# A change to a kernel

A Trainium2 kernel in Tile. Each change is traced through the code before it is run; then its result is given, and at the end why.

## The inputs

From the reference program:

~~~python
D_MODEL = 1024
BATCH = 1
SEQ = 1024
DEPTH = 2
DEC_BATCH = 8
DEC_SEQ = 1
PAST_LEN = 8192
PAGE_SIZE = 128
N_A_LAYERS = (DEPTH + 1) // 2
N_C_LAYERS = DEPTH // 2
A_HEADS = 4
A_DK = 128
A_DV = 128
A_KW = A_HEADS * A_DK
A_WIDTH = A_HEADS * A_DV
A_CHUNK = 32
B_WIDTH = D_MODEL - A_WIDTH
SC_WIDTH = 3
EVEN_SPLITS = (A_KW, 2 * A_KW, 2 * A_KW + A_WIDTH, 2 * A_KW + 2 * A_WIDTH,
               2 * A_KW + 2 * A_WIDTH + B_WIDTH, 2 * A_KW + 2 * A_WIDTH + 2 * B_WIDTH)
IN_EVEN = 2 * A_KW + 2 * A_WIDTH + 3 * B_WIDTH
M_INNER = 2 * D_MODEL
M_HEADDIM = 64
M_HEADS = M_INNER // M_HEADDIM
M_STATE = 128
M_GROUPS = 4
M_HPG = M_HEADS // M_GROUPS
M_CONV = 4
M_CHUNK = 64
M_GN = M_GROUPS * M_STATE
M_CONV_DIM = M_INNER + 2 * M_GN
IN_ODD = M_INNER + M_CONV_DIM + M_HEADS
D_FF = 4 * D_MODEL
EPS = 1e-6
kernel_name = 'hybrid_hgrn2_shortconv_ssd_step'
~~~

The reference program's inputs, by name, type and shape:

~~~text
x_prompt: float32 [1, 1024, 1024]
x_sample: float32 [8, 1, 1024]
c_prompt: float32 [1, 1024]
c_sample: float32 [8, 1024]
state_hgrn: float32 [1, 8, 4, 128, 128]
state_shortconv: float32 [1, 8, 2, 512]
state_ssm: float32 [1, 8, 32, 64, 128]
state_mconv: float32 [1, 8, 3, 3072]
ada_w: float32 [2, 1024, 6144]
ada_b: float32 [2, 6144]
norm_mix: float32 [2, 1024]
norm_mlp: float32 [2, 1024]
norm_final: float32 [1024]
w_in_even: float32 [1, 1024, 3584]
hgrn_lb: float32 [2, 512]
hgrn_gnorm: float32 [1, 128]
sc_w: float32 [1, 3, 512]
w_out_even: float32 [1, 1024, 1024]
w_in_odd: float32 [1, 1024, 5152]
mconv_w: float32 [1, 4, 3072]
mconv_b: float32 [1, 3072]
dt_bias: float32 [1, 32]
a_log: float32 [1, 32]
d_skip: float32 [1, 32]
m_norm: float32 [1, 2048]
w_out_odd: float32 [1, 2048, 1024]
mlp_w1: float32 [2, 1024, 4096]
mlp_w2: float32 [2, 4096, 1024]
~~~

## The kernel

This version passes the check below. Parts that the changes do not touch are left out, as marked.

~~~python
from contextlib import ExitStack
import concourse.bass as bass
import concourse.tile as tile
from concourse import mybir
from concourse._compat import with_exitstack
F32 = mybir.dt.float32
F32R = mybir.dt.float32r
BF16 = mybir.dt.bfloat16
I32 = mybir.dt.int32
AF = mybir.ActivationFunctionType
ALU = mybir.AluOpType
P = 128
D = 1024
KT = 8
T = 1024
NS = 8
TT = T + NS
EPS = 1e-6
NFF = 32
BLK = ((0, 256, 256), (256, 264, 256), (520, 512, 512), (0, 520, 512))
# ... lines 21 to 26 left out
N2, N3E, N3O, N3M = 8, 14, 6, 8
# ... lines 28 to 39 left out
def unit_order():
# ... lines 41 to 45 left out
    for l in range(2):
        if l == 1:
            o += odd_order()
        for c in range(NFF // 4):
            o += [(f"w1{l}", 4 * c + j) for j in range(4)] + [(f"w2{l}", 4 * c + j) for j in range(4)]
# ... lines 51 to 53 left out
    z = lambda i: [("o", 4 * (i % 4) + m) for m in range(4)]
    out = lambda i: [("oo", 4 * (i % 4) + m) for m in range(4)]
    o = [("dt", 0)] + bcx(0)
    for i in range(8):
        if i == 3:
            o += z(3) + out(2) + [("dt", 0)] + bcx(4)
        else:
            o += (bcx(i + 1) if i < 7 else []) + z(i) + (out(i - 1) if i else [])
    return o + out(7)
HX = TT // 2
# ... lines 64 to 73 stand in the diff
    o = []
    units = unit_order()
# ... lines 76 to 82 stand in the diff
class Background:
    def __init__(self):
        self.gens = []
        self.width, self.rate, self.due = 2, 1.0, 0.0
    def add(self, g, first=False):
        self.gens.insert(0 if first else len(self.gens), g)
        return g
    def step(self, g):
        if next(g, self) is self:
            self.gens.remove(g)
    def tick(self, n=1):
        self.due += n * self.rate
        while self.due >= 1.0:
# ... lines 96 to 98 left out
    def drain(self, *which):
        for g in which:
            while g in self.gens:
                self.step(g if self.width == 1 else self.gens[0])
@with_exitstack
def kernel_body(ctx: ExitStack, tc: tile.TileContext, A: dict):
    nc = tc.nc
    V, S, PE = nc.vector, nc.scalar, nc.tensor
    cst = ctx.enter_context(tc.tile_pool(name="cst", bufs=1))
    big = ctx.enter_context(tc.tile_pool(name="big", bufs=1))
    wp = ctx.enter_context(tc.tile_pool(name="wp", bufs=1))
    tp = ctx.enter_context(tc.tile_pool(name="tp", bufs=1))
    dr = ctx.enter_context(tc.tile_pool(name="dr", bufs=1, space=bass.MemoryType.DRAM))
    class Phase:
# ... lines 113 to 125 stand in the diff
    def t3(w=W2, dt=F32):
        t = ph.pool.tile([P, W2], dt, name="t3", tag="t3", bufs=ph.n3)
        return t[:, :w]
    def sm(w):
# ... lines 130 to 151 stand in the diff
    ct = cst.tile([P, KT, 32], F32, name="ct")
    dma(ct, A["cT"])
    dma(cv, A["cvec"])
    dma(cm, A["cmat"])
    def vec(name, i=0, w=1):
        o = _V[name][0]
        return cv[:, o + i:o + i + w]
    ident = cm[:, 0:128]
    cmask = cm[:, 128:256]
    dmask = cm[:, 256:384].bitcast(I32)
# ... lines 162 to 169 left out
    def new_x(dt=F32):
        return big.tile([P, KT, TT], dt, name="x", tag="x")
    x = new_x()
    table = [None]
    def act(out, in_, func, **kw):
        if func in (AF.Exp, AF.Ln):
            if table[0] != "le":
                tc.keep_in_program_order(S.preload_act_table_set("natural_log_exp_and_others"))
                table[0] = "le"
        elif func in (AF.Sigmoid, AF.Silu):
            table[0] = func
# ... lines 181 to 187 stand in the diff
            if todo:
                i, k = todo.pop(0)
                rs = [alloc(512) for _ in range(4)]
                for j, raw in enumerate(rs):
                    dma(raw, A["ada"][i + j][:, k * 512:k * 512 + 512])
                raws.append(rs)
        load()
# ... lines 195 to 205 stand in the diff
            pm = psm()
            for q in range(4):
                PE.transpose(pm[:, q * P:q * P + P], st[:, q * P:q * P + P], ident)
            i0 = 48 * l + 16 * g
            V.tensor_add(mod[:, i0:i0 + 16, :].rearrange("p (j q) b -> p j q b", q=4),
                         pm.rearrange("p (q j b) -> p j q b", q=4, j=4)[:, :, :, 0:9],
                         vec("adab", i0, 16).rearrange("p (j q) -> p j q", q=4).unsqueeze(3)
                         .broadcast_to([P, 4, 4, 9]))
            yield
    ada = [iter(())]
    def ada_steps(n):
        for _ in range(n):
            next(ada[0], None)
    def mi(l, comp):
        return l * 48 + comp * 8
    def make_amod(l, comp, nname, a=None, ks=slice(0, KT)):
        if a is None:
            a = cst.tile([P, KT, 9], F32, name="am", tag="am", bufs=2)
        i, n = mi(l, comp) + ks.start, ks.stop - ks.start
# ... lines 225 to 228 left out
    WIDX = {}
    for u in unit_order():
        if u not in WIDX:
            WIDX[u] = len(WIDX)
    wpos = [0]
    units = []
    limit = [0]
    def load_unit(kind, idx):
        raw = wp.tile([P, 1024], F32, name="raw", tag="raw", bufs=2)
        dma(raw, A["W"][WIDX[(kind, idx)]])
# ... lines 239 to 260 stand in the diff
            r[q] = t3(512)
            V.tensor_add(r[q], *((a11, a21) if q == 7 else (a12, s2)))
        return r.pop(q)
    def prep(kind, idx):
        pool, sfx, n = wp, "", 3
        if ph.extra_w:
            ph.nw += 1
            if ph.nw % (3 + ph.extra_w) < ph.extra_w:
                pool, sfx, n = ph.pool, "x", ph.extra_w
        if (kind[:2], idx) == ("w2", NFF - 1):
            t = big.tile([P, 4160], F32R, name="wx", tag="hB", bufs=2)
            hi, lo = t[:, 0:1024], t[:, 1024:2048]
            raw = load_unit(kind, idx)
            S.copy(hi, raw)
            V.tensor_sub(lo, raw, hi.bitcast(F32))
            return hi, lo
# ... lines 277 to 284 stand in the diff
            return hi, lo
        raw = load_unit(kind, idx)
        S.copy(hi, raw)
        V.tensor_sub(lo, raw, hi.bitcast(F32))
        return hi, lo
    def need(kind, idx):
# ... lines 291 to 297 stand in the diff
        return u
    def mm3(pt, trip, first=True, last=True):
        n = len(trip)
        for i, (wh, wl, xh, xl) in enumerate(trip):
            PE.matmul(pt, wh, xh, start=first and i == 0, stop=False)
            PE.matmul(pt, wh, xl, start=False, stop=False)
            PE.matmul(pt, wl, xh, start=False, stop=last and i == n - 1)
    def new_h(hf, tag=None):
        n = HALF_N[hf]
        tag = tag or ("hA", "hB")[hf]
        hh = big.tile([P, KT, n], F32R, name="hh", tag=tag, bufs=2, padded_shape=[P, KT, 520])
        hl = big.tile([P, KT, n], F32R, name="hl", tag=tag, bufs=2, padded_shape=[P, KT, 520])
# ... lines 310 to 315 left out
    def h_trip(unit, b, ks=range(KT)):
        hi, lo = unit
        return [(hi[:, k * P:k * P + P], lo[:, k * P:k * P + P]) + hsl(k, b) for k in ks]
    def gemm_h(unit, b):
        pt = pg()[:, :BLK[b][1]]
        mm3(pt, h_trip(unit, b))
        return pt
    def rms(sq, n):
        out = []
        for o, w in ((0, n),) if n <= 512 else ((0, 256), (256, n - 256)):
            pt = psm()
            PE.matmul(pt[:, :w], ones, sq[:, o:o + w], start=True, stop=True)
            out.append((o, w, pt))
        return out
    def newton(pts, n, cnt, l=None):
        l = t2(n) if l is None else l
        v = t2(n)
# ... lines 333 to 336 left out
        q = t2(n)
        S.activation(q, l, AF.Square)
        V.tensor_mul(q, q, v)
        V.scalar_tensor_tensor(l, q, 3.0, l, op0=ALU.subtract, op1=ALU.mult)
        return l
    class Norm:
        def __init__(self, b):
            self.b, self.acc, self.prev = b, None, None
        def add(self, m):
            s, n, _ = BLK[self.b]
            if self.acc is None:
                self.acc = t2(n)
                S.activation(self.acc, x[:, m, s:s + n], AF.Square)
            else:
                q = t2(n)
                S.activation(q, x[:, m, s:s + n], AF.Square)
                V.tensor_add(self.acc, self.acc, q)
        def rstd(self, r=None):
            s, n, _ = BLK[self.b]
            return newton(rms(self.acc, n), n, D, r)
        def finish(self, am, shi):
            for _ in self.finish_gen(am, shi):
                pass
        def finish_gen(self, am, shi, r=None):
            s, n, npr = BLK[self.b]
            if r is None:
# ... lines 363 to 365 left out
            for k in range(KT):
                q = t2(npr)
                V.scalar_tensor_tensor(q, x[:, k, s:s + npr], am[:, k, 0:1], r[:, :npr], op0=ALU.mult, op1=ALU.mult)
                hs = hh[:, k, o:o + npr]
                S.activation(hs, q, AF.Identity, bias=mod[:, shi + k, 0:1])
                V.scalar_tensor_tensor(hl[:, k, o:o + npr], q, mod[:, shi + k, 0:1], hs.bitcast(F32),
# ... lines 372 to 374 left out
            if npr < n:
                q = sm(64).rearrange("p (k b) -> p k b", b=NS)
                V.tensor_mul(q, x[:, :, 512:520], r[:, npr:n].unsqueeze(1).broadcast_to([P, KT, NS]))
                V.tensor_mul(q, q, am[:, :, 1:9])
                V.tensor_add(q, q, mod[:, shi:shi + 8, 1:9])
                hs = hh[:, :, o + npr:o + n]
                S.copy(hs, q)
                V.tensor_sub(hl[:, :, o + npr:o + n], q, hs.bitcast(F32))
    class Resid:
        def __init__(self, gi):
            self.gi = gi
            self.acc = tp.tile([P, KT, NS], F32, name="racc", tag="racc", bufs=2)
            V.memset(self.acc, 0.0)
        def add(self, m, b, pt):
            s, n, npr = BLK[b]
            V.scalar_tensor_tensor(x[:, m, s:s + npr], pt[:, :npr], mod[:, self.gi + m, 0:1], x[:, m, s:s + npr],
                                   op0=ALU.mult, op1=ALU.add)
            if npr < n:
                V.tensor_add(self.acc[:, m, :], pt[:, npr:n], self.acc[:, m, :])
        def fin_sample(self, m):
            V.tensor_mul(self.acc[:, m, :], self.acc[:, m, :], mod[:, self.gi + m, 1:9])
            V.tensor_add(x[:, m, 512:520], x[:, m, 512:520], self.acc[:, m, :])
    def out_tile(ws, srcs, res, m, b):
        n = BLK[b][1]
        pt = pg()
        mm3(pt[:, :n], [w + s(b) for w, s in zip(ws, srcs)])
        res.add(m, b, pt[:, :n])
    def out_seq(ws, srcs, res):
        seq = [(m, b) for m in range(KT) for b in range(3)]
        seq[:6] = [(0, 0), (0, 1), (1, 0), (1, 1), (0, 2), (1, 2)]
        for i, (m, b) in enumerate(seq):
            out_tile(ws(m), srcs, res, m, b)
            if i % 2:
                bg.tick()
    def late(nm, gen):
        for m in range(KT):
# ... lines 411 to 416 stand in the diff
            nm = Norm(g) if last(g) else None
            for m in range(KT):
                for b in GRP[g]:
                    out_tile(ws(m), srcs, res, m, b)
                if 1 in GRP[g]:
                    res.fin_sample(m)
                if nm and g not in lazy:
                    nm.add(m)
                if g != 0 or m == 1:
                    bg.tick()
            if nm:
                gen = last(g)(nm)
                hgen[g] = bg.add(late(nm, gen) if g in lazy else gen)
    def rows(units):
        return lambda m: [(hi[:, m * P:m * P + P], lo[:, m * P:m * P + P]) for hi, lo in units]
# ... lines 432 to 434 left out
    FW = 1040
    def new_ff():
        return (ph.pool.tile([P, FW], F32R, name="ffh", tag="ffh", bufs=ph.nff),
                ph.pool.tile([P, FW], F32R, name="ffl", tag="ffl", bufs=ph.nff))
    def ff_src(ff):
        return lambda b: (ff[0][:, BLK[b][0]:BLK[b][0] + BLK[b][1]], ff[1][:, BLK[b][0]:BLK[b][0] + BLK[b][1]])
    def split_to(hi, lo, src):
        S.copy(hi, src)
        V.tensor_sub(lo, src, hi.bitcast(F32))
    M = {}
    xd = dr.tile([P, KT, TT], F32, name="xd")
    def spill(b):
        s, n, _ = BLK[b]
        for k in range(0, KT, 2):
            dma_aux(xd[:, k:k + 2, s:s + n], x[:, k:k + 2, s:s + n])
    def mlp_norm(nm, am, shi, r=None):
        b = nm.b
        s, n, npr = BLK[b]
        if b == 3:
            M["B1"] = [big.tile([P, KT, HX], F32R, name="hh", tag="hA", bufs=2, padded_shape=[P, KT, 520])
                       for _ in range(2)]
        if r is None:
            r = nm.rstd()
            yield
        if npr < n:
            q = x[:, :, 512:520]
            V.tensor_mul(q, q, r[:, npr:n].unsqueeze(1).broadcast_to([P, KT, NS]))
            V.tensor_mul(q, q, am[:, :, 1:9])
            V.tensor_add(q, q, mod[:, shi:shi + 8, 1:9])
        for k in range(KT):
# ... lines 465 to 467 left out
            if b == 3:
                split_to(M["B1"][0][:, k], M["B1"][1][:, k], x[:, k, 0:HX])
            if k % 2:
                yield
    def mlp_sums():
        hs = lambda k, i: x[:, k, i * HX:i * HX + HX]
        Q = [big.tile([P, KT, HX], F32R, name="hh", tag="hB", bufs=2, padded_shape=[P, KT, 520]) for _ in range(2)]
        R = [ph.pool.tile([P, KT, HX], F32R, name="hr", tag="hr", bufs=2, padded_shape=[P, KT, 520]) for _ in range(2)]
        B1 = M["B1"]
        M["Q"], M["R"] = Q, R
        M[1] = [(B1[0][:, k], B1[1][:, k]) for k in range(4)]
        M[2] = [(B1[0][:, 4 + k], B1[1][:, 4 + k]) for k in range(4)]
        M[3] = [(Q[0][:, k], Q[1][:, k]) for k in range(4)]
        M[7] = [(Q[0][:, 4 + k], Q[1][:, 4 + k]) for k in range(4)]
        M[5] = [(R[0][:, k], R[1][:, k]) for k in range(4)]
        M[6] = [(R[0][:, 4 + k], R[1][:, 4 + k]) for k in range(4)]
        yield
        h2 = lambda k, i: x[:, k:k + 2, i * HX:i * HX + HX]
        o2 = lambda t, k: (t[0][:, k:k + 2], t[1][:, k:k + 2])
        for k in (0, 2):
            V.tensor_sub(h2(k, 1), h2(4 + k, 1), h2(k, 1))
            V.tensor_add(h2(k, 0), h2(k, 0), h2(k, 1))
            split_to(*o2(R, 4 + k), h2(k, 0))
            yield
# ... lines 492 to 497 stand in the diff
            split_to(*o2(R, k), h2(4 + k, 1))
            yield
        ts = [t2(HX) for _ in range(4)]
        for k in range(4):
            V.tensor_sub(ts[k], hs(k, 0), hs(4 + k, 0))
        yield
        X = M["X"] = new_x(F32R)
        M[4] = [(X[:, k, 0:HX], X[:, k, HX:TT]) for k in range(4)]
        for k in range(4):
# ... lines 507 to 513 stand in the diff
        v2 = lambda a: a.rearrange("p (a t) -> p a t", a=2)
        saved, keep, U = {}, {}, {}
        stage = [0]
        def ff_out(m, half, src, sign):
            r = src
            S.activation(r, r, AF.Relu, scale=sign)
            S.activation(r, r, AF.Square)
            if stage[0] is None:
                hi, lo = t2(HX, F32R), t2(HX, F32R)
                split_to(hi, lo, r)
                for i, a in enumerate((hi, lo)):
                    dma_aux(fd[m][:, i, half * HX:half * HX + HX], a)
            else:
                k = 4 + stage[0] % 4
                stage[0] += 1
                hi, lo = (M["X"][:, k, i * HX:i * HX + HX] for i in range(2))
                split_to(hi, lo, r)
                dma_aux(fd[m][:, :, half * HX:half * HX + HX], v2(M["X"][:, k]))
        def product(w, q, pt):
            o, (hi, lo) = w
            for hb in range(2):
                c = slice(hb * HX // 2, (hb + 1) * HX // 2)
                mm3(pt[:, hb, 0:HX // 2], [(hi[:, o + k * P:o + k * P + P], lo[:, o + k * P:o + k * P + P],
                                            M[q][k][0][:, c], M[q][k][1][:, c]) for k in range(4)])
        def load_ff(c):
# ... lines 539 to 556 stand in the diff
                sums = bg.add(mlp_sums())
# ... lines 558 to 614 stand in the diff
                    ws = quads({j: need(f"w2{l}", 4 * c + j)})
                    for m in (2 * j, 2 * j + 1):
                        for b in range(3):
                            out_tile(ws(m), srcs, res, m, b)
                            bg.tick()
            else:
                out_last(quads([need(f"w2{l}", 4 * c + j) for j in range(4)]), srcs, res, lorder, last)
    lbt = cst.tile([P, 4], F32, name="lbt")
    lbo = cst.tile([P, 4], F32, name="lbo")
    def hgrn_consts():
# ... lines 625 to 642 left out
    def hgrn_gen(h, hf, st, carry, ff):
# ... lines 644 to 646 left out
        f = st.pop("f")
        V.tensor_scalar(f, f, lbo[:, h:h + 1], lbt[:, h:h + 1], op0=ALU.mult, op1=ALU.add)
        k = t3(n)
# ... lines 650 to 656 left out
        V.tensor_tensor_scan(B, scanm, B, 0.0, op0=ALU.mult, op1=ALU.add)
# ... lines 658 to 665 left out
        o = t3(n)
        dm = o[:, :512]
        V.tensor_sub(v8(dm), B8, B8[:, :, 31:32].broadcast_to([P, 8, 64]))
        kd = t3(512)
        act(kd, dm, AF.Exp, scale=-1.0)
        ge = t3(512)
# ... lines 672 to 674 left out
        xx = t3(512)
# ... lines 676 to 680 left out
        q = st.pop("q")
        q4 = v4(q[:, :512])
        if hf == 0:
            qs = sm(8)
            V.tensor_copy(qs, q[:, 512:520])
# ... lines 686 to 691 left out
        at = k[:, :512]
# ... lines 693 to 695 left out
        pa = psm()
# ... lines 697 to 700 left out
        px = psm()
        for sb in range(4):
            PE.matmul(px[0:64, sb * 64:sb * 64 + 64], x4[:, sb, 0:64], x4[:, sb, 64:P], start=True, stop=True)
        S.copy(at4[0:64, :, 64:P], px[0:64, 0:256].rearrange("p (a t) -> p a t", t=64))
        yield
        while "v" not in st:
            yield
        vt = st.pop("v")
        pt = psm()
        for sb in range(4):
            PE.transpose(pt[:, sb * P:sb * P + P], vt[:, sb * P:sb * P + P], ident)
        if hf == 0:
            vd = dr.tile([NS, P], F32, name="vd", tag="vd", bufs=2)
            dma(vd.rearrange("b p -> p b"), vt[:, 512:520])
        vn = vt[:, :512]
        S.copy(vn, pt)
        pt = psm()
# ... lines 718 to 720 left out
        S.copy(kn, pt)
        yield
        pd = psm()
        for sb in range(4):
            PE.matmul(pd[:, sb * P:sb * P + P], kn[:, sb * P:sb * P + P], vn[:, sb * P:sb * P + P],
                      start=True, stop=True)
        Ss = []
        Sh = t3(512)
        yield
        for sb in range(4):
            Ss.append(carry.get("S"))
            Sn = Sh[:, sb * P:sb * P + P]
            if Ss[-1] is None:
                V.tensor_copy(Sn, pd[:, 0:P])
            else:
                V.scalar_tensor_tensor(Sn, Ss[-1], dec[:, sb:sb + 1], pd[:, sb * P:sb * P + P],
# ... lines 737 to 740 left out
        if hf == 0:
            vb = [t2(512), t2(512)]
# ... lines 743 to 745 left out
        po = psm()
        for sb in range(4):
            c = slice(sb * P, sb * P + P)
            PE.matmul(po[:, c], vn[:, c], at[:, c], start=True, stop=Ss[sb] is None)
            if Ss[sb] is not None:
                PE.matmul(po[:, c], Ss[sb], B[:, c], start=False, stop=True)
        S.copy(o[:, :512], po)
        yield
        if hf == 0:
            stts = []
            for qq in range(2):
                stt = t2(512)
# ... lines 758 to 764 left out
                stts.append(stt)
                yield
            pq = psm()
            for b in range(NS):
                PE.matmul(pq[:, b:b + 1], stts[b // 4][:, (b % 4) * P:(b % 4) * P + P], qs[:, b:b + 1],
# ... lines 770 to 772 left out
            S.copy(o[:, 512:520], pq[:, 0:8])
        while "g" not in st:
            yield
        g = st.pop("g")
        t0 = 520 * hf
        sq = t2(n)
# ... lines 779 to 784 left out
        V.scalar_tensor_tensor(r, r, gnh, g, op0=ALU.mult, op1=ALU.mult)
        yield
        split_to(ff[0][:, t0:t0 + n], ff[1][:, t0:t0 + n], r)
    def head(h, ff):
        carry = {}
        gens = []
        for hf in range(2):
            st = {}
            if hf and h == 0:
                bg.drain(hgen.pop(2))
            def evac(name, func):
                st["new" + name] = t3(HALF_N[hf])
                def ev(b, o, n, pt):
                    d = st["new" + name][:, o:o + n]
                    if func is None:
                        S.copy(d, pt)
# ... lines 801 to 804 left out
                    if b != 0:
                        st[name] = st.pop("new" + name)
                return ev
            def run(name, kind_idx, func):
                u = need(*kind_idx)
                unit_gemm(u, HALF_BLKS[hf], evac(name, func))
            if h == 0 and hf == 0:
                us = [need("e", h), need("e", 4 + h)]
                evs = [evac("q", None), evac("f", AF.Sigmoid)]
                pts = [(i, b, pg()[:, :BLK[b][1]]) for i in range(2) for b in range(2)]
                for ks in (range(4), range(4, KT)):
# ... lines 816 to 823 left out
            gens.append(bg.add(hgrn_gen(h, hf, st, carry, ff)))
# ... lines 825 to 827 left out
    def conv_uv(j):
        cgs = [t3(HALF_N[hf]) for hf in range(2)]
        w = lambda tap: vec("scw", tap * 4 + j)
        def ev_c(b, o, n, pt):
            S.copy(cgs[HALF[b]][:, o:o + n], pt)
        unit_gemm(need("e", 20 + j), (0, 1, 2), ev_c)
        us, outs = {}, []
        def ev_h(b, o, n, pt):
            hf = HALF[b]
            if hf not in us:
                us[hf] = t3(HALF_N[hf] + 2)
# ... lines 839 to 858 left out
            outs.append(c)
        unit_gemm(need("e", 24 + j), (0, 1, 2), ev_h)
# ... lines 861 to 868 left out
    def even_mixer(res, last):
# ... lines 870 to 877 left out
        bg.drain(*g01)
        out_seq(rows([need("eo", 0), need("eo", 1)]), [ff_src(f) for f in fa], res)
# ... lines 880 to 882 left out
        bg.drain(*g23)
        out_seq(rows([need("eo", 2), need("eo", 3)]), [ff_src(f) for f in fb], res)
        fa = [new_ff(), new_ff()]
        unit_gemm(need("e", 16), (0, 1, 2), conv_gate(c0, fa[0]))
        unit_gemm(need("e", 17), (0, 1, 2), conv_gate(c1, fa[1]))
        c0 = conv_uv(2)
        c1 = conv_uv(3)
        out_seq(rows([need("eo", 4), need("eo", 5)]), [ff_src(f) for f in fa], res)
        fa = [new_ff(), new_ff()]
        u0, u1 = need("e", 18), need("e", 19)
# ... lines 893 to 895 left out
        bg.width = 1
        out_last(rows([need("eo", 6), need("eo", 7)]), [ff_src(f) for f in fa], res, (3, 2), last, (2,))
# ... lines 898 to 903 left out
    def dtile(w=136):
        t = ph.pool.tile([P, 136], F32, name="dtr", tag="dtr", bufs=4)
        return t[:, :w]
    def odd_dt(hf, o):
        u = need("dt", 0)
        nt = 128 if hf else 136
        raw = dtile(nt)
        hs3 = ph.pool.tile([P, 4, P], F32, name="hs3", tag="hs3", bufs=2)
        def ev(b, oo, n, pt):
            r0 = OFF[b] // P
            for rr in range(BLK[b][2] // P):
                r = r0 + rr
                S.activation(raw[32 * r:32 * r + 32, 0:P], pt[32 * r:32 * r + 32, rr * P:rr * P + P], AF.Identity,
                             bias=vec("dtb")[32 * r:32 * r + 32])
            if b == 1:
                S.activation(raw[:, P:nt], pt[:, 256:264], AF.Identity, bias=vec("dtb"))
        unit_gemm(u, HALF_BLKS[hf], ev)
        e, q, z = dtile(nt), dtile(nt), dtile(nt)
        S.activation(e, raw, AF.Abs)
        act(e, e, AF.Exp, scale=-1.0)
        V.tensor_scalar(q, e, 2.0, None, op0=ALU.add)
# ... lines 925 to 930 left out
        V.scalar_tensor_tensor(q, q, 1.0, z, op0=ALU.add, op1=ALU.mult)
        V.tensor_scalar(q, q, 2.0, None, op0=ALU.mult)
        dtt = z
        V.scalar_tensor_tensor(dtt, raw, 0.0, q, op0=ALU.max, op1=ALU.add)
        da = e
        V.tensor_scalar(da, dtt, na, None, op0=ALU.mult)
        cs = raw
        V.tensor_tensor_scan(cs[:, 0:P], ones, da[:, 0:P], 0.0, op0=ALU.mult, op1=ALU.add)
        csd = dr.tile([P, P], F32, name="csd", tag="csd", bufs=2)
# ... lines 940 to 942 left out
        esd = dr.tile([P, P], F32, name="esd", tag="esd", bufs=2)
        dma(esd, ecs)
        cdd = dr.tile([P, 1], F32, name="cdd", tag="cdd", bufs=2)
# ... lines 946 to 951 left out
        if hf == 0:
# ... lines 953 to 957 left out
            o.dts = ph.pool.tile([P, 2, 16, NS], F32, name="dts")
# ... lines 959 to 962 left out
        def rest():
            yield
            yield
            pt = psm()
# ... lines 967 to 971 left out
        return bg.add(rest())
    def odd_conv(hf, t, unit, dst):
        n = HALF_N[hf]
        raw = t3(n + 3)
# ... lines 976 to 978 left out
        if hf == 0:
            V.memset(raw[:, 0:3], 0.0)
        else:
            V.tensor_copy(raw[:, 0:3], halo[:, t, :])
        def ev(b, o, nb, pt):
            S.copy(raw[:, 3 + o:3 + o + nb], pt)
# ... lines 985 to 987 left out
            for tap in (2, 1, 0):
                V.scalar_tensor_tensor(acc[:, 0:512], raw[:, tap:tap + 512], w(tap), acc[:, 0:512],
# ... lines 990 to 994 left out
        V.tensor_copy(halo[:, t, :], raw[:, 512:515])
        if hf == 0:
            V.tensor_copy(mxs[:, t, :], raw[:, 515:523])
    def odd_bcx(hf, g, o, before):
# ... lines 999 to 1002 left out
        for i in range(6):
            if i == 2:
                before()
            odd_conv(hf, ts[i], need("o", 16 + ts[i]), dst[i])
            silus.append(dst[i])
# ... lines 1008 to 1012 left out
    def odd_ssd(hf, g, o):
# ... lines 1014 to 1020 left out
        def load(r):
            hs = 32 * r + 8 * g
            Rs = []
            for q in range(2):
                R = t2(512)
                dma(R, o.csd[hs + 4 * q:hs + 4 * q + 4].rearrange("(o h) t -> o (h t)", o=1).broadcast_to([P, 512]))
                Rs.append(R)
            return Rs
        def load_e(r):
            hs = 32 * r + 8 * g
            if hf == 0 and r == 0:
                return None
            E = t2(512)
            for hh in range(2):
                ev = o.esd[hs:hs + 8].rearrange("(m h) t -> h m t", h=2)[hh:hh + 1]
# ... lines 1036 to 1038 left out
        pb = psm()
        for r in range(4):
            PE.transpose(pb[:, r * P:r * P + P], Bt[:, r * P:r * P + P], ident)
        Bn = t3(512)
        S.copy(Bn, pb)
        pc = psm()
# ... lines 1045 to 1047 left out
        cb = t3(512)
        V.tensor_mul(a4(cb), a4(pc), cmask.unsqueeze(1).broadcast_to([P, 4, P]))
        Rs = load(0)
        yield
        for r in range(4):
            c = slice(r * P, r * P + P)
            hs = 32 * r + 8 * g
            first = hf == 0 and r == 0
            nat8 = lambda i: o.nat[:, i, hs:hs + 8].unsqueeze(2).broadcast_to([P, 8, 64])
            px = psm()
            for m in range(4):
                PE.transpose(px[:, m * P:m * P + P], xt[m][:, c], ident)
            for q, R in enumerate(Rs):
                for hh in range(4):
                    S.activation(R[:, hh * P:hh * P + P], R[:, hh * P:hh * P + P], AF.Relu,
                                 bias=o.nat[:, 1, hs + 4 * q + hh:hs + 4 * q + hh + 1], scale=-1.0)
                act(R, R, AF.Exp, scale=-1.0)
            xd = t2(512)
            V.tensor_mul(v8(xd), v8(px), nat8(0))
            xw = t2(512)
            V.tensor_mul(v8(xw), v8(xd), nat8(2))
            for R in Rs:
                V.tensor_mul(a4(R), a4(R), cb[:, c].unsqueeze(1).broadcast_to([P, 4, P]))
# ... lines 1071 to 1073 left out
            yd = psm()
# ... lines 1075 to 1079 left out
            if not first:
                yo = psm()
                for m in range(4):
                    PE.matmul(yo[:, m * P:m * P + P], St[:, m * P:m * P + P], Ct[:, c], start=True, stop=True)
            dS = psm()
            PE.matmul(dS, Bn[:, c], xw, start=True, stop=True)
            if r < 3:
                Rs = load(r + 1)
# ... lines 1088 to 1091 left out
            else:
                V.tensor_mul(v8(St), v8(St), o.cd[:, hs:hs + 8].unsqueeze(2).broadcast_to([P, 8, 64]))
# ... lines 1094 to 1102 left out
    def alternate(*gs):
        gs = list(gs)
        while gs:
            for g in list(gs):
                if next(g, None_) is None_:
# ... lines 1108 to 1111 left out
    def odd_sample(g, o):
        par = 4 * (g % 2)
        ds = []
        for i in range(2):
            d = dr.tile([NS, P], F32, name="bcd", tag="bcd", bufs=4)
            dma(d.rearrange("b p -> p b"), o.bcz[:, par + i, 512:520])
            ds.append(d)
        yield
        yield
        dx = tp.tile([P, 4, 16], F32, name="dx", tag="dx", bufs=2)
        for q in range(2):
            bc = []
            for i in range(2):
                t = t3(512)
                dma(t, ds[i][4 * q:4 * q + 4].rearrange("(o b) p -> o (b p)", o=1).broadcast_to([P, 512]))
                bc.append(t)
            for m in range(4):
# ... lines 1129 to 1132 left out
                stt = t2(512)
# ... lines 1134 to 1147 left out
    def odd_z(hf, g, o):
        par = 4 * (g % 2)
        n = HALF_N[hf]
        for m in range(4):
            z = o.bcz[:, (2, 3, 6, 7)[m], 0:n]
            def ev(b, oo, nb, pt):
                S.copy(z[:, oo:oo + nb], pt)
            unit_gemm(need("o", 4 * g + m), HALF_BLKS[hf], ev)
            silus.append(z)
    def odd_norm(hf, g, o, srcs, spare=False):
# ... lines 1158 to 1160 left out
        for m in range(4):
            y = o.xy[:, par + m, 0:n]
            V.tensor_mul(y, y, o.bcz[:, (2, 3, 6, 7)[m], 0:n])
            q = t2(n)
            S.activation(q, y, AF.Square)
            if acc is None:
# ... lines 1167 to 1175 left out
        if spare:
            fs = [(t3(512, F32R), t2(512, F32R)) for _ in range(4)]
# ... lines 1178 to 1180 left out
        for m in range(4):
# ... lines 1182 to 1188 left out
            def src(b, f=f, f0=f0):
# ... lines 1190 to 1192 left out
            srcs.append(src)
            if m == 1:
                yield
    def odd_mixer(res, norm_half, last):
        nonlocal halo, mst, mxs
        halo = ph.pool.tile([P, 24, 3], F32, name="halo")
        mst = ph.pool.tile([P, 3, 24, NS], F32, name="mst")
        mxs = ph.pool.tile([P, 24, NS], F32, name="mxs")
# ... lines 1201 to 1206 left out
        Sp = ph.pool.tile([P, 4, 512], F32, name="ssd_state")
        o.S = [Sp[:, g] for g in range(4)]
        o.xy = big.tile([P, 8, 520], F32, name="xy", tag="hB", bufs=2)
        o.bcz = big.tile([P, 8, 520], F32, name="bcz", tag="hB", bufs=2)
        oh = [o, Odd()]
        oh[1].__dict__.update(o.__dict__)
        srcs = [[] for _ in range(8)]
        ssd, ng = [None] * 8, [None] * 8
        def bcx(i):
            if i >= 2:
                bg.drain(ssd[i - 2])
            if i % 4 == 0:
                dt = odd_dt(i // 4, oh[i // 4])
            def before():
                if i >= 2:
                    norm(i - 2)
                    bg.drain(ng[i - 2])
            odd_bcx(i // 4, i % 4, oh[i // 4], before)
            if i % 4 == 0:
                bg.drain(dt)
# ... lines 1227 to 1232 left out
        def norm(i, spare=False):
            if ng[i] is None:
                bg.drain(ssd[i])
# ... lines 1236 to 1239 left out
        def out(i):
            bg.drain(ng[i])
            hf, blks = i // 4, HALF_BLKS[i // 4]
            nm = Norm(2) if i == 7 else None
            for j in range(4):
                ws = quads({j: need("oo", 4 * (i % 4) + j)})
                for m in (2 * j, 2 * j + 1):
                    for b in blks:
                        out_tile(ws(m), srcs[i], res, m, b)
                    if m == FLUSH:
                        flush_silus()
                    if i == 3:
                        res.fin_sample(m)
# ... lines 1253 to 1255 left out
            if nm:
                bg.drain(*bg.gens)
                last(nm)
        bg.width, bg.rate = 1, RATE_A
        bg.add(norm_half[0][0]())
        bcx(0)
        for i in range(8):
            if i == 3:
# ... lines 1264 to 1266 left out
                bg.drain(hb)
# ... lines 1268 to 1283 left out
        out(7)
        bg.width, bg.rate = 1, 1.0
        dma(A["o_mcp"], halo)
        dma(A["o_mcs"][:, 0:2], mst[:, 1:3])
        dma(A["o_mcs"][:, 2], mxs)
    def upto(name):
        ends = {"even": [k for k, u in enumerate(order) if u[0] == "eo"][-1] + 1,
                "mlp0": [k for k, u in enumerate(order) if u[0] == "w20"][-1] + 1,
                "odd": [k for k, u in enumerate(order) if u[0] == "oo"][-1] + 1, "mlp1": len(order)}
        limit[0] = ends[name]
# ... lines 1294 to 1299 stand in the diff
            for q in range(2):
                dma(x[:, 4 * q:4 * q + 4, c], A["xT"][:, 4 * q:4 * q + 4, c])
        ada[0] = ada_gen(0, t3)
        load_x(3)
        nm = Norm(3)
        for m in range(KT):
            nm.add(m)
        r = nm.rstd()
        H[0], H[1] = new_h(0), new_h(1)
        ada_steps(KT + 2)
        am = make_amod(0, 1, "nmix")
        for _ in nm.finish_gen(am, mi(0, 0), r):
            pass
        def second():
            load_x(2)
            nm = Norm(2)
            for m in range(KT):
# ... lines 1317 to 1319 left out
            yield from nm.finish_gen(am, mi(0, 0))
        hgen[2] = bg.add(second())
        def to_mlp0(b):
            def gen(nm):
                if b == 3:
                    state["am"] = make_amod(0, 4, "nmlp")
                spill(b)
                yield from mlp_norm(nm, state["am"], mi(0, 3))
            return gen
        even_mixer(Resid(mi(0, 2)), to_mlp0)
        ada_steps(99)
    def to_odd(b):
        def gen(nm):
            state["am1"] = make_amod(1, 1, "nmix")
            H[0] = new_h(0)
# ... lines 1335 to 1343 stand in the diff
        r = []
        def sums():
            if state.get(amod) is None:
                state[amod] = make_amod(1, 4, "nmlp")
            nm = Norm(b)
            for m in range(KT):
                nm.add(m)
                if m % 2:
                    yield
            r.append(nm)
            r.append(nm.rstd(ph.pool.tile([P, W2], F32, name="rh", tag="rh", bufs=1)[:, :BLK[b][1]]))
        def finish():
            if comp:
                spill(b)
                yield
                yield from mlp_norm(r[0], state[amod], mi(1, comp), r[1])
            else:
                H[hf] = new_h(hf, tag)
                yield from r[0].finish_gen(state[amod], mi(1, comp), r[1])
        return sums, finish
    def to_mlp1(nm):
        spill(2)
# ... lines 1366 to 1371 stand in the diff
    nf = cst.tile([P, KT], F32, name="nf")
    V.tensor_scalar(nf, vec("nfin", 0, 8), -0.5, None, op0=ALU.mult)
    def to_out(nm):
        s, n, _ = BLK[nm.b]
        r = nm.rstd()
        yield
        for m in range(KT):
            y = x[:, m, s:s + n]
            V.scalar_tensor_tensor(y, y, nf[:, m:m + 1], r, op0=ALU.mult, op1=ALU.mult)
            if m % 2:
# ... lines 1382 to 1390 stand in the diff
def pack(inputs):
    import numpy as np
    I = {k: np.asarray(v) for k, v in inputs.items()}
    f = np.ascontiguousarray
    out = {}
    xt = np.concatenate([I["x_prompt"][0, :512], I["x_sample"][:, 0], I["x_prompt"][0, 512:]], axis=0).T
    out["xT"] = f(xt.reshape(KT, P, TT).transpose(1, 0, 2))
    ct = np.zeros((D, 32), np.float32)
    ct[:, 0:1] = I["c_prompt"].T
    ct[:, 1:9] = I["c_sample"].T
    out["cT"] = f(ct.reshape(KT, P, 32).transpose(1, 0, 2))
    aw = I["ada_w"]
    out["ada"] = f(aw.reshape(2, KT, P, 12, 512).transpose(0, 3, 2, 1, 4).reshape(24, P, KT * 512))
# ... lines 1404 to 1422 left out
    col = lambda w, m: w[:, m * P:m * P + P].reshape(KT, P, P).transpose(1, 0, 2).reshape(P, 1024)
# ... lines 1424 to 1431 left out
    for n, (kind, idx) in enumerate(seen):
        W[n] = get[kind](idx)
# ... lines 1434 to 1453 left out
def kernel(**inputs):
# ... lines 1455 to 1461 left out
    for name, a in arrays.items():
        aps[name] = nc.dram_tensor(name, a.shape, _mybir.dt.from_np(a.dtype), kind="ExternalInput").ap()
    for name, shape in _OUTS.items():
        aps[name] = nc.dram_tensor(name, shape, _mybir.dt.float32, kind="ExternalOutput").ap()
# ... lines 1466 to 1469 left out
~~~

## The check

Each version is built for the chip and then run in the instruction-level simulator with its race detector on. The run must end, and the outputs must be finite and agree with the reference within bounds. A version can fail by a data race, a semaphore race, a deadlock, NaN or inf, wrong values, a read of memory that it has not written, or a refusal by the build. The simulator fills memory that was never written with NaN and refuses most reads of bytes that still belong to an earlier tile. Tile gives a tile its slot at its first write; tiles of one tag take their slots in the order in which the code first writes them, while other ready work may be reordered; a deadlock over slots is found when the kernel is built. The race detector takes semaphore waits and drains, with what follows from them, as order. Queue order serves between TensorE's matmuls and transposes, except in the row-tile case below; on another engine it does not order a compute instruction's write after an earlier compute instruction's read, whatever the distance. It also counts as data races, when nothing orders them, two engines on one PSUM bank and 32-partition quadrant, reads included; two matmuls from different row tiles of one tiling mode into one bank and quadrant; and two Pool instructions in which different Q7 cores both read or both write the same 16 partitions, the cores being counted from each operand's start partition. A wait on an engine's compute instruction covers its earlier compute instructions. Most reads of SBUF or PSUM bytes last written under another tensor's name are refused, padding included.

## Change 1, to the kernel above

~~~diff
--- before.py
+++ after.py
@@ -64,10 +64,15 @@
 NPAIR = NFF // 2
 LEAD, TAIL = 8, 2
 PROD = (1, 6, 7, 5, 2, 4, 3)
-SPLIT = set(range(LEAD)) | set(range(NPAIR - TAIL, NPAIR))
-FRONT = [[(p, q) for p in r for q in (1, 2)] for r in (range(LEAD), range(NPAIR - TAIL, NPAIR))]
-BACK = lambda r: [(p, q) for p in r for q in PROD if p not in SPLIT or q not in (1, 2)]
-AOPS = FRONT[0] + BACK(range(NPAIR - TAIL - 1)) + FRONT[1] + BACK(range(NPAIR - TAIL - 1, NPAIR))
+ENDS = range(LEAD), range(NPAIR - TAIL, NPAIR)
+SPLIT = {p for r in ENDS for p in r}
+FRONT = [[(p, q) for p in r for q in (1, 2)] for r in ENDS]
+BACK = lambda r, qs=PROD: [(p, q) for p in r for q in qs if p not in SPLIT or q not in (1, 2)]
+AREST = (BACK(range(2, NPAIR - TAIL - 2)) + FRONT[1] + BACK(range(NPAIR - TAIL - 2, NPAIR - 1))
+         + BACK((NPAIR - 1,), (6, 7, 4, 5, 3)))
+AOPS = FRONT[0] + BACK((0, 1), (6, 7)) + BACK((0, 1), (5, 4, 3)) + AREST
+APREP = (FRONT[0] + BACK((0,), (6, 7, 4, 3)) + BACK((1,), (6, 7)) + BACK((0, 1), (5,)) + BACK((1,), (4, 3)) + AREST)
+APOS = {o: i for i, o in enumerate(APREP)}
 def pair_tiles(p):
     return 8 * (p // 4) + p % 4, 8 * (p // 4) + p % 4 + 4
 def work_order():
@@ -76,7 +81,7 @@
     for l in range(2):
         first = units.index((f"w1{l}", 0))
         o += units[:first] if l == 0 else odd_order()
-        o += [(f"a{l}", j) for j in range(len(AOPS) // 2)]
+        o += [(f"a{l}", j) for j in range(len(APREP) // 2)]
         for c in range(NFF // 4):
             o += [(f"w2{l}", 4 * c + j) for j in ((2, 3, 0, 1) if c == 0 else range(4))]
     return o
@@ -113,13 +118,13 @@
         pool = ps = None
         n3 = 0
         extra_w = 0
-        pairs = None
     ph = Phase()
-    def phase(ectx, name, n3=0, extra_w=0, nff=2, pairs=False):
+    def phase(ectx, name, n3=0, extra_w=0, nff=2):
         ph.pool = ectx.enter_context(tc.tile_pool(name=name, bufs=1))
+        ph.n3, ph.extra_w, ph.nw, ph.nff = n3, extra_w, 0, nff
+    def psum(ectx, name, npg=4, npsm=4, npd=0):
         ph.ps = ectx.enter_context(tc.tile_pool(name="ps" + name, bufs=1, space=bass.MemoryType.PSUM))
-        ph.n3, ph.extra_w, ph.nw, ph.nff = n3, extra_w, 0, nff
-        ph.pairs = [] if pairs else None
+        ph.npg, ph.npsm, ph.npd = npg, npsm, npd
     def t2(w=W2, dt=F32):
         t = tp.tile([P, W2], dt, name="t2", tag="t2", bufs=N2)
         return t[:, :w]
@@ -130,22 +135,17 @@
         t = tp.tile([P, 64], F32, name="sm", tag="sm", bufs=6)
         return t[:, :w]
     def pd():
-        return ph.ps.tile([P, 2, 512], F32, name="pd", tag="pd", bufs=4)
+        return ph.ps.tile([P, 2, 512], F32, name="pd", tag="pd", bufs=ph.npd)
     def pg():
-        if ph.pairs is None:
-            return ph.ps.tile([P, 512], F32, name="pg", tag="pg", bufs=4)
-        if not ph.pairs:
-            t = pd()
-            ph.pairs += [t[:, 0], t[:, 1]]
-        return ph.pairs.pop(0)
+        return ph.ps.tile([P, 512], F32, name="pg", tag="pg", bufs=ph.npg)
     def psm():
-        if ph.pairs is not None:
-            return pd()[:, 0]
-        return ph.ps.tile([P, 512], F32, name="psm", tag="psm", bufs=4)
+        if not ph.npsm:
+            return ph.ps.tile([P, 2, 512], F32, name="pm", tag="pd", bufs=ph.npd)[:, 0]
+        return ph.ps.tile([P, 512], F32, name="psm", tag="psm", bufs=ph.npsm)
     def dma(out, in_):
         nc.sync.dma_start(out=out, in_=in_)
     def dma_aux(out, in_):
-        nc.gpsimd.dma_start(out=out, in_=in_)
+        tc.keep_in_program_order(nc.gpsimd.dma_start(out=out, in_=in_))
     bg = Background()
     cv = cst.tile([P, NV], F32, name="cv")
     cm = cst.tile([P, NCM], F32, name="cm")
@@ -181,7 +181,7 @@
         S.activation(out, in_, func, **kw)
     mod = cst.tile([P, 96, 9], F32, name="mod")
     act(ct, ct, AF.Silu)
-    def ada_gen(l, alloc):
+    def ada_gen(l, alloc, rest=None):
         todo = [(12 * l + 4 * g, k) for g in range(3) for k in range(KT)]
         raws = []
         def load():
@@ -195,11 +195,14 @@
         yield
         for g in range(3):
             pt = psm()
+            if not raws:
+                load()
             for k in range(KT):
                 for j, raw in enumerate(raws.pop(0)):
                     PE.matmul(pt[32 * j:32 * j + 32], ct[:, k], raw, start=k == 0, stop=k == KT - 1,
                               tile_position=(0, 32 * j))
-                load()
+                if (g, k) != (rest, KT - 1):
+                    load()
                 yield
             st = alloc(512)
             S.copy(st, pt)
@@ -239,22 +242,20 @@
         return raw
     asrc = {}
     def operand(l, p, q):
-        lead = p in SPLIT and q in (1, 2)
-        key = (l, p, lead)
+        key = (l, p)
         m1, m2 = pair_tiles(p)
         if key not in asrc:
             r = asrc[key] = {}
             w = load_unit(f"w1{l}", m1)
             a11, a12 = w[:, 0:512], w[:, 512:1024]
             r[1], r[2] = a11, a12
-            if not lead:
-                w = load_unit(f"w1{l}", m2)
-                a21, a22 = w[:, 0:512], w[:, 512:1024]
-                r[4] = a22
-                r[5], r[6] = t3(512), t3(512)
-                V.tensor_add(r[5], a21, a22)
-                V.tensor_add(r[6], r[5], a11)
-                r["a"] = a11, a12, a21, r[6]
+            w = load_unit(f"w1{l}", m2)
+            a21, a22 = w[:, 0:512], w[:, 512:1024]
+            r[4] = a22
+            r[5], r[6] = t3(512), t3(512)
+            V.tensor_add(r[5], a21, a22)
+            V.tensor_add(r[6], r[5], a11)
+            r["a"] = a11, a12, a21, r[6]
         r = asrc[key]
         if q in (7, 3):
             a11, a12, a21, s2 = r["a"]
@@ -277,8 +278,14 @@
         hi = pool.tile([P, 1024], F32R, name="whi", tag="whi" + sfx, bufs=n)
         lo = pool.tile([P, 1024], F32R, name="wlo", tag="wlo" + sfx, bufs=n)
         if kind[0] == "a":
+            l, ops = int(kind[1]), APREP[2 * idx:2 * idx + 2]
+            if ops in ([(p, 1), (p, 2)] for p in SPLIT):
+                raw = load_unit(f"w1{l}", pair_tiles(ops[0][0])[0])
+                S.copy(hi, raw)
+                V.tensor_sub(lo, raw, hi.bitcast(F32))
+                return hi, lo
             for i in range(2):
-                src = operand(int(kind[1]), *AOPS[2 * idx + i])
+                src = operand(l, *ops[i])
                 c = slice(512 * i, 512 * i + 512)
                 S.copy(hi[:, c], src)
                 V.tensor_sub(lo[:, c], src, hi[:, c].bitcast(F32))
@@ -291,7 +298,8 @@
         i = wpos[0]
         assert order[i] == (kind, idx), (i, order[i], kind, idx)
         wpos[0] += 1
-        ada_steps(1)
+        if kind[0] != "a":
+            ada_steps(1)
         while len(units) <= min(i + AHEAD, max(i, limit[0] - 1)):
             units.append(prep(*order[len(units)]))
         u, units[i] = units[i], None
@@ -411,6 +419,8 @@
             nm.add(m)
             if m % 2:
                 yield
+        for _ in range(4):
+            yield
         yield from gen
     def out_last(ws, srcs, res, grps, last, lazy=()):
         for g in grps:
@@ -492,6 +502,11 @@
         for k in (0, 2):
             split_to(*o2(Q, 4 + k), h2(k, 1))
             yield
+    def mlp_more_sums():
+        hs = lambda k, i: x[:, k, i * HX:i * HX + HX]
+        h2 = lambda k, i: x[:, k:k + 2, i * HX:i * HX + HX]
+        o2 = lambda t, k: (t[0][:, k:k + 2], t[1][:, k:k + 2])
+        Q, R = M["Q"], M["R"]
         for k in (0, 2):
             split_to(*o2(Q, k), h2(4 + k, 1))
             V.tensor_sub(h2(4 + k, 1), h2(k, 0), h2(4 + k, 1))
@@ -507,7 +522,7 @@
             split_to(*M[4][k], ts[k])
             if k % 2:
                 yield
-    def mlp(l, res, last, lorder=(3, 2), more=iter(())):
+    def mlp(l, ctx_b, res, last, lorder=(3, 2)):
         nonlocal x
         bg.width = 1
         fd = [dr.tile([P, 2, TT], F32R, name="fd", tag=f"fd{i}") for i in range(NFF)]
@@ -539,18 +554,23 @@
             pool, tag = ((big, "hA"), (ph.pool, "hr"), (big, "hB"), (ph.pool, "hr"), (big, "hB"), (ph.pool, "hr"),
                          (big, "hA"), (ph.pool, "hr"))[c]
             ffs = [pool.tile([P, 4, FW], F32R, name="ffc", tag=tag, bufs=2) for _ in range(2)]
+            yield ffs
             for j in range(4):
                 for i in range(2):
                     dma_aux(ffs[i][:, j, 0:TT], fd[4 * c + j][:, i])
-            return ffs
+                    yield
         def kept(p):
             if p in SPLIT and p not in saved:
                 saved[p] = t3(HX)
                 dma_aux(saved[p], keep[p])
-        cur = None
+        e = ctx.enter_context(ExitStack())
+        psum(e, f"a{l}", 0, 0, 4)
+        ada_steps(3)
+        got, ffs = [], None
         for i, (p, q) in enumerate(AOPS):
-            if i % 2 == 0:
-                cur = need(f"a{l}", i // 2)
+            n = APOS[p, q]
+            while len(got) <= n // 2:
+                got.append(need(f"a{l}", len(got)))
             if i == 0:
                 stage[0] = None
                 bg.drain(hgen.pop(3, None))
@@ -558,57 +578,67 @@
                 bg.step(sums)
             elif i == 2 * LEAD:
                 bg.drain(hgen.pop(2), sums)
+                sums = bg.add(mlp_more_sums())
+            elif i == 2 * LEAD + 4:
+                bg.drain(sums)
                 stage[0] = 0
             elif p == NPAIR - 1 and q not in (1, 2):
                 stage[0] = None
             if q == 6:
                 kept(p)
-            elif q == 7 and p + 1 < NPAIR:
+            elif q == 4 and p + 1 in keep:
                 kept(p + 1)
-            w = (512 * (i % 2), cur)
+            w = 512 * (n % 2), got[n // 2]
             m1, m2 = pair_tiles(p)
             pt = pd()
             product(w, q, pt)
             pv = pt[:, :, 0:HX // 2]
             if q == 1:
-                U[1] = t2(HX)
-                S.copy(v2(U[1]), pv)
+                U[p, 1] = t2(HX)
+                S.copy(v2(U[p, 1]), pv)
                 if p in SPLIT:
                     keep[p] = dr.tile([P, HX], F32, name="kept", tag=f"kept{p}")
-                    dma_aux(keep[p], U[1])
+                    dma_aux(keep[p], U[p, 1])
             elif q == 6:
-                U[1], U[2] = saved.pop(p, U[1]), t2(HX)
-                V.tensor_sub(v2(U[2]), v2(U[1]), pv)
+                U[p, 1], U[p, 2] = saved.pop(p, U[p, 1]), t2(HX)
+                V.tensor_sub(v2(U[p, 2]), v2(U[p, 1]), pv)
             elif q == 7:
-                U[3] = t2(HX)
-                V.tensor_add(v2(U[3]), pv, v2(U[2]))
+                U[p, 3] = t2(HX)
+                V.tensor_add(v2(U[p, 3]), pv, v2(U[p, 2]))
             elif q == 5:
                 c = t2(HX)
-                V.tensor_add(v2(c), pv, v2(U[3]))
-                V.tensor_add(v2(U[2]), pv, v2(U[2]))
+                V.tensor_add(v2(c), pv, v2(U[p, 3]))
+                V.tensor_add(v2(U[p, 2]), pv, v2(U[p, 2]))
                 ff_out(m2, 1, c, -1.0)
             elif q == 2:
-                c = t2(HX) if p in SPLIT else U[1]
-                V.tensor_add(v2(c), pv, v2(U[1]))
+                c = t2(HX) if p in SPLIT else U[p, 1]
+                V.tensor_add(v2(c), pv, v2(U[p, 1]))
                 ff_out(m1, 0, c, 1.0)
             elif q == 4:
-                V.tensor_add(v2(U[3]), pv, v2(U[3]))
-                ff_out(m2, 0, U[3], -1.0)
+                c = U[p, 3] if p < NPAIR - 1 else t2(HX)
+                V.tensor_add(v2(c), pv, v2(U[p, 3]))
+                ff_out(m2, 0, c, -1.0)
                 if p == NPAIR - 1:
                     x = new_x()
                     for k in (4, 5, 6, 7, 0, 1, 2, 3):
                         dma_aux(x[:, k], xd[:, k])
             else:
-                V.tensor_add(v2(U[2]), pv, v2(U[2]))
-                ff_out(m1, 1, U[2], 1.0)
+                V.tensor_add(v2(U[p, 2]), pv, v2(U[p, 2]))
+                ff_out(m1, 1, U[p, 2], 1.0)
             if (p, q) == FRONT[1][-1]:
-                ffs = load_ff(0)
+                ff0 = load_ff(0)
+                ffs = next(ff0)
+            elif ffs:
+                next(ff0, None)
             bg.tick(2)
-        ada[0] = more
+            if i < 2 * LEAD:
+                ada_steps(1)
+        e.close()
+        psum(ctx_b, f"b{l}", 6, 2)
         NCH = NFF // 4
         for c in range(NCH):
             if c:
-                ffs = load_ff(c)
+                ffs, *_ = load_ff(c)
             srcs = [ff_src((ffs[0][:, j], ffs[1][:, j])) for j in range(4)]
             if c < NCH - 1:
                 for j in (2, 3, 0, 1) if c == 0 else range(4):
@@ -1294,6 +1324,7 @@
     state = {}
     with ExitStack() as e:
         phase(e, "even", n3=N3E)
+        psum(e, "even")
         upto("even")
         def load_x(g):
             c = slice(BLK[g][0], BLK[g][0] + BLK[g][1])
@@ -1335,9 +1366,10 @@
             yield from nm.finish_gen(state["am1"], mi(1, 0))
         return gen if b == 3 else None
     with ExitStack() as e:
-        phase(e, "mlp0", n3=N3M, pairs=True)
+        phase(e, "mlp0", n3=N3M)
         upto("mlp0")
-        mlp(0, Resid(mi(0, 5)), to_odd, more=ada_gen(1, t2))
+        ada[0] = ada_gen(1, lambda w: t2(w) if ph.npg else t3(w), 1)
+        mlp(0, e, Resid(mi(0, 5)), to_odd)
         ada_steps(99)
         bg.drain(*bg.gens)
     def half_norm(b, hf, tag, amod, comp):
@@ -1366,6 +1398,7 @@
         hgen[2] = bg.add(mlp_norm(nm, state["am2"], mi(1, 3)))
     with ExitStack() as e:
         phase(e, "odd", n3=N3O)
+        psum(e, "odd")
         upto("odd")
         odd_mixer(Resid(mi(1, 2)), (half_norm(2, 1, "hA", "am1", 0), half_norm(3, 0, "hA", "am2", 3)),
                   to_mlp1)
@@ -1382,9 +1415,9 @@
                 dma(A["o_y"][m - 1:m + 1, :, s:s + n].rearrange("m p t -> p m t"), x[:, m - 1:m + 1, s:s + n])
                 yield
     with ExitStack() as e:
-        phase(e, "mlp1", n3=N3M, pairs=True)
+        phase(e, "mlp1", n3=N3M)
         upto("mlp1")
-        mlp(1, Resid(mi(1, 5)), lambda b: to_out, (2, 1, 0))
+        mlp(1, e, Resid(mi(1, 5)), lambda b: to_out, (2, 1, 0))
         bg.drain(*bg.gens)
 _OUTS = {"o_y": (KT, P, TT), "o_hgp": (4, P, P), "o_hgs": (4, P, NS * P), "o_scp": (P, 4, 2), "o_scs": (P, 4, NS, 2),
          "o_ssp": (4, P, 512), "o_sss": (16, P, NS * P), "o_mcp": (P, 24, 3), "o_mcs": (P, 3, 24, NS)}
~~~

### Trace

1. Hunks in order.
- Order lists: AOPS (execution), APREP (weight preparation) and APOS (map between them).
- `work_order` counts APREP.
- PSUM pools leave `phase` for `psum`. Banks: even/odd 4+4, A part pd 4×2, B part 6+2.
- `psm` without npsm takes tag pd.
- `dma_aux` is kept in program order.
- `ada_gen` gains `rest`.
- `operand` key and `prep` change; leading units load one raw tile directly.
- `need` skips ada for "a".
- `late` gains four yields.
- `mlp_sums` is split in two.
- `load_ff` becomes a generator.
- The product loop uses `got`, keys U by pair and moves the `kept` calls.
- Callers follow.

2. Counts. NPAIR=16, SPLIT={0..7,14,15}. APREP starts with 16 FRONT ops, then 4+2+2+2 = 26. AREST: pairs 2–7 give 30, pairs 8–11 give 28, FRONT[1] 4, pairs 12–14 give 7+7+5 = 19, pair 15 gives 5; sum 86. The total is 112 = 7·16, so 56 units, each op once. AOPS has 16+4+6+86 = 112. FRONT[1] starts at position 84, which is even, so units 42 and 43 are exactly `[(p, 1), (p, 2)]` and take the direct path. The old key's third field is no longer needed.

3. Operand availability. At i=16..19 run (0,6),(0,7),(1,6),(1,7). They read M[6]=R[4+k] and M[7]=Q[4+k]. Both are written in the `mlp_sums` part drained at i=16. M[5], M[3] and M[4] come from `mlp_more_sums`, drained at i=20 before (0,5). No `ff_out` runs in 16..19, so `stage[0]` staying None until X exists is harmless. The split keeps the in-place x updates in their old order.

4. Arithmetic under reordering. Normal order is 6,7,5,(2),4,3. (p,5) reads U3, then updates U2; (p,4) updates U3 afterwards. For pair 15 the order is 6,7,4,5,3, and `c = U[p, 3] if p < NPAIR - 1 else t2(HX)` leaves U3 intact for product 5. Product 3 follows 5 in every pair. Keys U[p, …] separate pairs 0 and 1. Values hold.

5. Weight slots, three per whi tag. Units: 8=(0,6)(0,7), 9=(0,4)(0,3), 10=(1,6)(1,7), 11=(0,5)(1,5), 12=(1,4)(1,3), 13=(2,6)(2,7). Execution takes 8, 10, 11, 9, 11, 12. Unit 12 needs a free slot: unit 10's last read is at i=19, unit 9's at i=22. Can unit 12's copy, traced before it, block i=22? Products 20..22 need units 9 and 11 (already prepared), M, and pd slots; none needs unit 12. Other ready work may pass the blocked copy.

6. The pd slot for i=22 needs the release of i=18, which reads `saved[1]`, a t3 tile filled by `kept(1)` at i=18. t3 tiles written earlier in code must be first written first. With AHEAD=2, need(10) prepares unit 12, whose r[3] is one V.tensor_add on pair 1's raws and needs no whi slot. It goes through. Were AHEAD 3, unit 13 would also precede `kept(1)`; its r[5], r[6] would wait for raw slots held by unit 12's copy, which can take unit 10's slot after i=19, so no cycle goes through i=22. AHEAD's line is left out; three slots suggest i..i+2, but that is not printed.

7. Raw tiles, two slots. Pair 0's raws are last read by unit 9, prepared before unit 10 loads pair 1's. Unit 11 reads only r[5] tiles. Unit 12 finishes pair 1's raws before unit 13. This is why APREP differs from AOPS.

8. `kept` at (0,4): `p + 1 in keep` is true for 1, but saved[1] was popped at i=18, so keep[1] is loaded again into a t3 tile nobody reads. Its first write follows unit 13's r tiles. Later `dma_aux` stores queue behind it. Products (0,4) and (0,3) depend on none of them: stage slots 4..7 hold (0,5),(0,4),(0,3),(1,5), and only (1,4) needs the first, whose store precedes this load. The load is wasted but not circular.

9. t2, eight slots. At i=20 live: U of pairs 0 and 1 (four) and `ts` (four). Tile c for (0,5) waits for a `ts` release, which follows its split into X. X needs only the old x's readers, all traced before. It clears.

10. ada steps. Step 1 loads; 2–9 are g=0; 10 finishes; 11–18 are g=1; 19 finishes. `ada_steps(3)` plus 16 gives 19, and `rest=1` suppresses the load at (1,7), so no t3 raw crosses. Group 2 resumes in the B part with `if not raws: load()`, t2 and the B PSUM pool, so no PSUM tile spans `e.close()`. Peak in t3: four held, with the next four reusing slots after the matmuls, beside the r tiles; no cycle.

11. ada in pd: four column tiles write quadrants 0..3 of one bank, start at k=0 each. The zero region is bank × quadrant, as the Trainium skill's PSUM page states, so groups do not clear one another. PSUM totals 8 banks in each configuration.

12. `load_ff(0)` is created at (15,2). Its DMAs into tag hA wait for B1, still read by (12,1)…(13,2). With program order, stores of (12,5),(12,2),(12,4),(12,3) queue behind. These four fill X's stages, whose former stores precede the load. (13,5) waits on a stage, but its PSUM tile is already read into c. (13,1),(13,6),(13,7),(13,2) need t2 tiles only: pair 13 takes U1, U2, U3 and c, and pair 12's are freed by the splits. (13,2) runs, B1 frees, and the queue moves. Eight `next` calls fit in the 24 remaining products; `ffs, *_ = load_ff(c)` runs the rest whole. fd[0..3] are all stored by then.

13. Pair 15: `x = new_x()` reuses X's slot after (15,4), X's last reader; products 5 and 3 read R and Q, and stage None sends results through t2. The xd loads queue after the store of (15,4), which needs nothing from them.

14. Weighing. Values, unit positions and pools are consistent. The riskiest new access is the out-of-order reading of unit 9 after unit 12's preparation is traced, with `kept(1)` at i=18 behind it in the t3 order. It closes because unit 12 can take unit 10's whi slot, last read at i=19. The forecast is a pass; the residual risk is a slot deadlock there or in the ordered DMA queue.

Verdict before the run: it passes the check (chance of passing: 73 in 100).

### Result

The version passed the check. It also gave the right result on a Trainium2 chip.

## Why change 1 passed

A near version deadlocked:

~~~text
DeadlockException: Deadlock detected!
Tile racc_21366 (needed by I-21367, InstMemset from kernel.py::395) is waiting for a slot of tag 'racc' (without tag= or offset=, a tile's tag is its name) of pool 'tp' (bufs=2); all of that tag's slots are held by racc_12561, racc_5046.
Tile raw_8438 (needed by I-8439, InstDMACopy from kernel.py::146) is waiting for a slot of tag 'raw' (without tag= or offset=, a tile's tag is its name) of pool 'wp' (bufs=2); all of that tag's slots are held by raw_8370, raw_8372.
If the tiles on a line above must be live at the same time, raise bufs= for their tag or give some of them another tag.
  line 1498, in kernel: with _tile.TileContext(nc) as tc:
~~~

From that version to this one:

~~~diff
--- before.py
+++ after.py
@@ -69,5 +69,5 @@
 FRONT = [[(p, q) for p in r for q in (1, 2)] for r in ENDS]
 BACK = lambda r, qs=PROD: [(p, q) for p in r for q in qs if p not in SPLIT or q not in (1, 2)]
-AREST = (BACK(range(2, NPAIR - TAIL - 1)) + FRONT[1] + BACK(range(NPAIR - TAIL - 1, NPAIR - 1))
+AREST = (BACK(range(2, NPAIR - TAIL - 2)) + FRONT[1] + BACK(range(NPAIR - TAIL - 2, NPAIR - 1))
          + BACK((NPAIR - 1,), (6, 7, 4, 5, 3)))
 AOPS = FRONT[0] + BACK((0, 1), (6, 7)) + BACK((0, 1), (5, 4, 3)) + AREST
@@ -616,6 +616,7 @@
                 ff_out(m1, 0, c, 1.0)
             elif q == 4:
-                V.tensor_add(v2(U[p, 3]), pv, v2(U[p, 3]))
-                ff_out(m2, 0, U[p, 3], -1.0)
+                c = U[p, 3] if p < NPAIR - 1 else t2(HX)
+                V.tensor_add(v2(c), pv, v2(U[p, 3]))
+                ff_out(m2, 0, c, -1.0)
                 if p == NPAIR - 1:
                     x = new_x()
~~~

The risky place is the `raw` tag, with two slots. `operand` now loads both weight tiles of a pair under `key = (l, p)`. Only the direct branch `if ops in ([(p, 1), (p, 2)] for p in SPLIT)` keeps front products out of it, and it matches only when a front pair fills one unit, so it must start at an even APREP position. Here FRONT[1] starts at 26 + 30 + 28 = 84, so units 42 and 43 match.

With `range(2, NPAIR - TAIL - 1)` the start is 26 + 30 + 35 = 91. The units become (12,3)(14,1), (14,2)(15,1), (15,2)(13,1), and none matches. `operand` then loads two raws for pair 14, which `r["a"]` and `r[4]` need for products 7, 4 and 3, prepared much later. Pair 15's load comes first and finds both slots held. That is the message's raw_8438 behind raw_8370 and raw_8372 (likely these pairs; it names none). The racc line is likely downstream: a later `Resid` waiting on work that never proceeds. The rule comes from the code and the message.

The other differing lines guard a value: for pair 15, product 4 precedes 5, and an in-place U[p, 3] would already be changed and squared when 5 reads it (not run, since the deadlock ends that build).

The trace in hindsight. Step 6 has a detail wrong: unit 12's r[3] adds the raw half a12 to the t3 tile r[6], not raws alone; it still needs no whi slot. Step 2 decided it: FRONT[1] "starts at position 84, which is even", so units 42 and 43 take the direct path. Recounted, 84 is right. The trace did not say what an odd start would do to the two `raw` slots, and step 14 ranked unit 9 and `kept(1)` as riskiest instead. Step 4 correctly closed the second difference, the separate `c` for pair 15. Step 7 checked raw slots only for pairs 0 and 1. Step 6 set out from a look-ahead of 2, whose line is left out. The result settles the doubts about slots and about the ordered DMA queue for this build.

To carry over. When a reordered list is cut into fixed-size units and a special branch matches whole units, count the start position of each special group, and ask which pool slots the general branch would hold if the match failed.
